# A change to a kernel

A Trainium2 kernel in Tile. Each change is traced through the code before it is run; then its result is given, and at the end why.

## The inputs

From the reference program:

~~~python
D_MODEL = 1024
BATCH = 1
SEQ = 256
DEPTH = 2
N_A_LAYERS = DEPTH // 2
N_B_LAYERS = DEPTH - N_A_LAYERS
CHUNK = 128
A_EXPAND = 2
A_WIDTH = A_EXPAND * D_MODEL
A_GROUPS = 16
A_GROUP_DIM = A_WIDTH // A_GROUPS
HEAD_DIM = 64
N_Q_HEADS = D_MODEL // HEAD_DIM
N_KV_HEADS = max(1, N_Q_HEADS // 8)
Q_PER_KV = N_Q_HEADS // N_KV_HEADS
B_WIDTH = N_Q_HEADS * HEAD_DIM
KV_WIDTH = N_KV_HEADS * HEAD_DIM
WINDOW = 128
ROPE_THETA = 10000.0
EPS = 1e-5
DEPTH_2 = 1
N_HEADS_NA = 8
N_HEADS_DIL = 8
D_NA = N_HEADS_NA * HEAD_DIM
D_DIL = N_HEADS_DIL * HEAD_DIM
D_MIX = D_NA + D_DIL
GRID_W = 64
NA_ROWS_MAX = 8
NA_COLS = 16
DIL_CONFIGS = ((128, 1), (512, 4), (2048, 16))
Q_BLOCK = 128
PEER_HEADS = 8
PEER_NKEYS = 128
PEER_N = PEER_NKEYS * PEER_NKEYS
PEER_DKEY = 256
PEER_TOPK = 16
PEER_TOKEN_BLOCK = 128
EPS_2 = 1e-6
_drawn_inputs = setup_inputs
def setup_inputs(seed=0):
    out = dict(first_inputs(seed))
    for name, value in second_inputs(seed + 1).items():
        if name != "x":
            out[name + "_2"] = value
    return out
def setup_inputs(seed=0):
    import zlib
    import numpy as np
    out = dict(_drawn_inputs(seed))
    spreads = {}
    factors = {'a_norm_g': 2.884,
     'a_ln_g': 7.664,
     'a_ln_b': 7.675,
     'a_bs': 3.901,
     'kv_norm_g': 5.844,
     'b_kv': 2.689,
     'b_norm_g': 5.599,
     'b_bq': 6.683,
     'b_sinks': 2.951,
     'norm1_g_2': 3.843,
     'na_rpb_2': 2.723,
     'out_norm_na_g_2': 60.495,
     'out_norm_dil_g_2': 57.524,
     'final_g_2': 22.632,
     'norm2_g_2': 15.012}
    for name, (base, spread) in spreads.items():
        noise = np.random.default_rng([zlib.crc32(name.encode()), seed]).standard_normal(out[name].shape)
        drawn = base * np.exp(spread * noise) if base else spread * noise
        out[name] = __import__('jax').numpy.asarray(drawn.astype(out[name].dtype))
    for name, factor in factors.items():
        out[name] = (out[name] * factor).astype(out[name].dtype)
    return out
~~~

## The kernel

This version passes the check below. Parts that the changes do not touch are left out, as marked.

~~~python
import math
from contextlib import ExitStack
import numpy as np
import concourse.bass as bass
import concourse.tile as tile
from concourse import mybir
from concourse._compat import with_exitstack
from concourse.masks import make_identity
import concourse._compat as _compat
def _warn_once_fixed(msg, *args, **kwargs):
    pass
_compat.warn_once_per_call_stack = _warn_once_fixed
_compat.log.warn_once_per_call_stack = _warn_once_fixed
try:
    import concourse.bass as _b
    _b.log.warn_once_per_call_stack = _warn_once_fixed
except Exception:
    pass
F32 = mybir.dt.float32
BF16 = mybir.dt.bfloat16
F32R = mybir.dt.float32r
I32 = mybir.dt.int32
U32 = mybir.dt.uint32
AF = mybir.ActivationFunctionType
OP = mybir.AluOpType
AX = mybir.AxisListType
PSUM = bass.MemoryType.PSUM
DRAM = bass.MemoryType.DRAM
P = 128
S = 256
D = 1024
NT = 2
EPS_A = 1e-5
EPS_B = 1e-6
RT_D = 1.0 / 32.0
BIG = 1e30
V_AN, V_KVN, V_BN, V_OG, V_C, V_BS, NV = 0, 8, 16, 24, 32, 40, 56
class Model:
    def __init__(self, ctx, tc, a, out):
        self.ctx, self.tc, self.nc, self.a, self.out = ctx, tc, tc.nc, a, out
        nc = self.nc
        self.C = ctx.enter_context(tc.tile_pool(name="const", bufs=1))
        self.SM = ctx.enter_context(tc.tile_pool(name="small", bufs=2))
        self.ST = ctx.enter_context(tc.tile_pool(name="stream", bufs=1))
        self.HP = ctx.enter_context(tc.tile_pool(name="hT", bufs=1))
        self.PP = ctx.enter_context(tc.tile_pool(name="psum", bufs=4, space=PSUM))
        self.DR = ctx.enter_context(tc.tile_pool(name="dram", bufs=1, space=DRAM))
# ... lines 48 to 58 left out
    POOL_B = 14
# ... lines 60 to 62 left out
    WARM = (11, 8, 4, 4)
    ENG_D = 15
    ENG_BO, ENG_C, ENG_CO = (15, 15), (15, 15, 15, 15, 15, 15), (15, 15)
    WQ_A, WQ_B = 4, 8
    def plan(self, units):
        self.units = units
        self.loaded = 0
        self.split_to = 0
        self.taken = 0
        self.raws, self.pairs = {}, {}
        new = lambda pool, j: tuple(pool.tile([P, 1024], F32R, name=f"{x}{j}") for x in ("hi", "lo"))
        self.free = [(new(self.ST, j), "") for j in range(self.HB)]
        self.free += [(new(self.ST2, j), "deep") for j in range(self.HB, self.HB + self.HB2)]
        self.held = {}
        self.frozen, self.later = False, []
    def more_pairs(self, pool, n):
        for j in range(n):
            pair = tuple(pool.tile([P, 1024], F32R, name=f"{x}x{j}") for x in ("hi", "lo"))
            self.free.append((pair, "once"))
    def load_to(self, n):
        while self.loaded < min(n, len(self.units)):
            src, na = self.units[self.loaded][:2]
            raw = self.ST.tile([P, 1024], F32, name="raw", tag="raw", bufs=self.RB)
            self.nc.sync.dma_start(raw.rearrange("p (a b) -> p a b", a=na), src)
            self.raws[self.loaded] = raw
            self.loaded += 1
    def pair_for(self, i):
        if i == len(self.units) - 1:
            return tuple(self.PV.tile([P, 1024], F32R, name=n, tag=n, bufs=1) for n in ("hi", "lo")), "once"
        for j, (pair, kind) in enumerate(self.free):
            if kind != "deep" or self.units[i][4]:
                return self.free.pop(j)
        return None
    def split_upto(self, n):
        nc = self.nc
        while self.split_to < min(n, len(self.units)) and not self.frozen:
# ... lines 99 to 106 left out
            raw = self.raws.pop(i)
            e = nc.gpsimd if eng == "pool" else nc.vector
            if scale is None:
                nc.scalar.activation(hi, raw, AF.Copy)
# ... lines 111 to 121 left out
    def ahead(self, base):
        for i in sorted(self.held):
            if i < base:
                pair, kind = self.held.pop(i)
                if kind != "once":
                    self.free.append((pair, kind))
        self.split_upto(len(self.units) - (0 if base >= len(self.units) - self.HB - 1 else 1))
    def thaw(self):
        for f in self.later:
            f()
        self.frozen, self.later = False, []
        self.ahead(0)
    def next_unit(self):
        i = self.taken
        self.taken += 1
        self.ahead(i)
        return self.pairs.pop(i)
    def take(self, n):
        i = self.taken
        self.taken += n
        self.ahead(i)
        assert self.split_to >= i + n
        return [self.pairs.pop(i + j) for j in range(n)], lambda j: self.ahead(i + j + 1)
    def defer(self, n, fn):
        self.due.append((self.clock + n, fn))
# ... lines 147 to 165 left out
    def drain_bg(self):
        while self.bg:
            assert self.bg[0]() is not False
            self.bg.pop(0)
    def drain_due(self):
        due, self.due = sorted(self.due, key=lambda q: q[0]), []
        for _, f in due:
            f()
    def warm(self, n):
        ps = self.o_tile()
        for _ in range(n):
            self.nc.tensor.matmul(ps[:, :384], self.spin[:, :P], self.spin, start=True, stop=True)
    def constants(self):
        nc, C, a = self.nc, self.C, self.a
        self.spin = C.tile([P, 384], BF16, name="spin")
        nc.vector.memset(self.spin, 1.0)
        self.warm(self.WARM[0])
        self.vec = C.tile([P, NV], F32, name="vec")
# ... lines 184 to 190 left out
        self.ident = C.tile([P, P], F32, name="ident")
        make_identity(nc, self.ident)
        self.ones = C.tile([P, P], F32R, name="ones")
        nc.vector.memset(self.ones.bitcast(F32), 1.0)
        self.mhalf = C.tile([P, 4], F32, name="mhalf")
        nc.gpsimd.memset(self.mhalf, -0.5)
        self.iota = C.tile([P, P], F32, name="iota")
        nc.gpsimd.iota(self.iota, pattern=[[1, P]], base=0, channel_multiplier=0,
                       allow_small_or_imprecise_dtypes=True)
    def rows(self, pool, name, n, tag=None):
        t = pool.tile([P, n], F32, name=name, tag=tag or name)
        src = self.a[name]
        self.nc.gpsimd.dma_start(t, bass.AP(tensor=src.tensor, offset=src.offset, ap=[[0, P], [1, n]]))
        return t
    def rstd(self, ss, n, eps):
        nc = self.nc
        m = ss.shape[1]
        v = self.SM.tile([P, m], F32, name="rs_v", tag=f"rs_v{m}")
        nc.gpsimd.tensor_scalar(v, ss, 1.0 / n, eps, op0=OP.mult, op1=OP.add)
        r = self.SM.tile([P, m], F32, name="rs_r", tag=f"rs_r{m}", bufs=4)
        nc.gpsimd.tensor_tensor(r, v, self.mhalf[:, :m], op=OP.pow)
        return r
    def rstd_of(self, s0, s1, eps):
        nc = self.nc
        m = s0.shape[1]
        v = self.SM.tile([P, m], F32, name="rs_v", tag=f"rs_v{m}")
        nc.vector.scalar_tensor_tensor(v, s0, eps, s1, op0=OP.add, op1=OP.add)
        r = self.SM.tile([P, m], F32, name="rs_r", tag=f"rs_r{m}", bufs=4)
        nc.gpsimd.tensor_tensor(r, v, self.mhalf[:, :m], op=OP.pow)
        return r
    def rstd2(self, s2, eps1, eps2):
        nc = self.nc
        m = self.SM.tile([P, 2], F32, name="rs_m", tag="rs_m")
        nc.vector.scalar_tensor_tensor(m[:, 0:1], s2[:, 0, 0:1], eps1, s2[:, 1, 0:1], op0=OP.add, op1=OP.add)
        nc.vector.tensor_tensor(m[:, 1:2], s2[:, 0, 1:2], s2[:, 1, 1:2], op=OP.add)
        nc.vector.scalar_tensor_tensor(m[:, 1:2], m[:, 0:1], eps2, m[:, 1:2], op0=OP.mult, op1=OP.add)
        r = self.SM.tile([P, 2], F32, name="rs_r12", tag="rs_r12", bufs=4)
        nc.gpsimd.tensor_tensor(r, m, self.mhalf[:, :2], op=OP.pow)
        return r[:, 0:1], r[:, 1:2]
    def sumsq(self, src, out_col, scale=1.0):
        nc = self.nc
        junk = self.SM.tile([P, src.shape[1]], BF16, name="junk", tag="junk", bufs=1)
        nc.scalar.activation(junk, src, AF.Square, scale=scale, accum_out=out_col)
    def transposes(self, src, kts, dst, scale=None, src_k0=0, bank=None):
        nc = self.nc
        hi, lo = dst
        def turn(k):
            ps = (bank or self.tr_tile)().rearrange("p (a b) -> p a b", a=2)
            for j in range(2):
                for t in range(NT):
                    kk = k + j - src_k0
                    nc.tensor.transpose(ps[:, j, t * P:(t + 1) * P], src[:, t, kk * P:(kk + 1) * P], self.ident)
            return ps
        if scale is None:
            for k in kts[::2]:
                ps = turn(k)
                nc.scalar.activation(hi[:, k:k + 2], ps, AF.Copy)
                nc.vector.tensor_tensor(lo[:, k:k + 2], ps, hi[:, k:k + 2].bitcast(F32), op=OP.subtract)
            return
        for k0 in kts[::4]:
            both = [(k, turn(k)) for k in (k0, k0 + 2)]
            for j in range(2):
                for k, ps in both:
                    sc = scale[:, k + j:k + j + 1]
                    nc.scalar.activation(hi[:, k + j], ps[:, j], AF.Copy, scale=sc)
                    nc.vector.scalar_tensor_tensor(lo[:, k + j], ps[:, j], sc, hi[:, k + j].bitcast(F32),
                                                   op0=OP.mult, op1=OP.subtract)
    def transposes_tok(self, src, t, dst):
        nc = self.nc
        hi, lo = dst
        ts = slice(t * P, (t + 1) * P)
        for g in range(2):
            ps = self.tr_tile()
            for j in range(4):
                k = 4 * g + j
                nc.tensor.transpose(ps[:, j * P:(j + 1) * P], src[:, k * P:(k + 1) * P], self.ident)
            gs, pv = slice(4 * g, 4 * g + 4), ps.rearrange("p (k t) -> p k t", k=4)
            nc.scalar.activation(hi[:, gs, ts], pv, AF.Copy)
            nc.vector.tensor_tensor(lo[:, gs, ts], pv, hi[:, gs, ts].bitcast(F32), op=OP.subtract)
    def modulate(self, dst, r, shift):
        for n in range(2):
            ns = slice(n * 512, (n + 1) * 512)
            self.nc.vector.scalar_tensor_tensor(dst[:, ns], dst[:, ns], r, shift[:, ns], op0=OP.mult, op1=OP.add)
    def mm3(self, out, l, r, start, stop, shared=False):
        nc = self.nc
        nc.tensor.matmul(out, l[0], r[0], start=start, stop=False, skip_group_check=shared)
        nc.tensor.matmul(out, l[0], r[1], start=False, stop=False, skip_group_check=shared)
        nc.tensor.matmul(out, l[1], r[0], start=False, stop=stop, skip_group_check=shared)
    def mm_tile(self):
        return self.PP.tile([P, 512], F32, name="mm", tag="mm")
    def tr_tile(self):
        return self.PP.tile([P, 512], F32, name="tr", tag="tr", bufs=3)
    def o_tile(self):
        return self.PP.tile([P, 512], F32, name="o", tag="o", bufs=1)
    def gemm(self, hT, k0=0, nk=8, width=512, ps=None, first=True, last=True, per=2):
        ps = ps or [self.mm_tile() for _ in range(NT)]
# ... lines 287 to 297 left out
    def gemm_by_tile(self, hT, parts, first, after, hold=False):
# ... lines 299 to 322 left out
    def wunits(self, w, col, k0=0, nk=8, per=2, width=512, scale=None, eng="dve"):
        res = []
        for u in range(nk // per):
            r0 = (k0 + u * per) * P
            res.append((w[r0:r0 + per * P, col:col + width].rearrange("(k p) n -> p k n", p=P), per,
                        None if scale is None else scale + k0 + u * per,
                        eng if isinstance(eng, str) else ("pool", "dve")[eng >> u & 1], True))
        return res
    def u_eng(self, b):
        return "pool" if b < self.POOL_B else "dve"
# ... lines 333 to 365 left out
    def ada_plan(self, silu=True):
        nc = self.nc
        self.silu_c = self.C.tile([P, 8], F32, name="silu_c")
        nc.scalar.activation(self.silu_c, self.vec[:, V_C:V_C + 8], AF.Silu)
        self.mods = {}
    def ada_pieces(self, pieces, tile, gtiles, pair=None):
# ... lines 372 to 374 left out
        def load(pc, k):
            raw[pc, k] = tile("ada", 2)
            nc.gpsimd.dma_start(raw[pc, k], a["ada_w"][k * P:(k + 1) * P, pc * 1024:(pc + 1) * 1024])
        def step(i):
            pc, k = seq[i]
            row = lambda n: bass.AP(tensor=a[n].tensor, offset=a[n].offset + (pc * D if n == "ada_b" else 0),
                                    ap=[[0, P], [1, D]])
            if k == 0:
                load(pc, 0)
                if pc in (1, 4):
                    nc.gpsimd.dma_start(gtiles[pc], row("norm1_g" if pc == 1 else "norm2_g"))
            if k == 5 and pc not in (2, 4):
                bias[pc] = tile("ada_b", 1) if pc == 5 else gtiles[2 if pc < 2 else 4]
                nc.gpsimd.dma_start(bias[pc], row("ada_b"))
            if k < 7:
                load(pc, k + 1)
# ... lines 391 to 399 left out
        def finish(pc):
            hi = lo = None
            if pair:
                hi, lo = pair()
                nc.scalar.activation(hi, acc[pc], AF.Copy)
                nc.gpsimd.tensor_tensor(lo, acc[pc], hi.bitcast(F32), op=OP.subtract)
            if pc not in bias:
                bias[pc] = tile("ada_acc", 1) if pair else tile("ada", 2)
                src = a["ada_b"]
                nc.gpsimd.dma_start(bias[pc], bass.AP(tensor=src.tensor, offset=src.offset + pc * D, ap=[[0, P], [1, D]]))
            self.defer(self.ADA_L if pair or pc == 4 else 0, lambda: product(pc, hi, lo, bias.pop(pc)))
        def product(pc, hi, lo, bias):
# ... lines 412 to 428 left out
    def block_a(self):
        nc, a = self.nc, self.a
        ctx = ExitStack()
        PA = ctx.enter_context(self.tc.tile_pool(name="pa", bufs=1))
        h, hT = self.h, self.hT
        self.load_to(self.RB)
        wsT = PA.tile([P, 16, P], F32, name="wsT")
        ln_g = PA.tile([P, 2048], F32, name="a_ln_g")
        ln_b = PA.tile([P, 2048], F32, name="a_ln_b")
        def late_loads():
            for t, n in ((ln_g, "a_ln_g"), (ln_b, "a_ln_b")):
                nc.gpsimd.dma_start(t, bass.AP(tensor=a[n].tensor, offset=a[n].offset, ap=[[0, P], [1, 2048]]))
            nc.gpsimd.dma_start(wsT, a["wsT"])
            nc.gpsimd.affine_select(wsT, wsT, pattern=[[0, 16], [1, P]], compare_op=OP.is_ge, fill=0.0,
                                    base=0, channel_multiplier=-1)
        self.defer(4, late_loads)
        self.ada_plan()
        tile = lambda n, b, t=F32: PA.tile([P, 1024], t, name=n, tag=n, bufs=b)
        pair = lambda: (tile("ada", 2, F32R), tile("ada", 2, F32R))
        self.gt = [self.G12.tile([P, D], F32, name=f"mod{i}") for i in range(3)]
        self.ada_units = self.ada_pieces((0, 1, 2), tile, dict(enumerate(self.gt)), pair)
        self.defer(8, lambda: setattr(self, "ada_rate", 0.5))
        self.transposes(h, list(range(self.T0)), hT, scale=self.vec[:, V_AN:V_AN + 8])
        self.warm(self.WARM[1])
        self.split_upto(1)
        self.transposes(h, list(range(self.T0, 8)), hT, scale=self.vec[:, V_AN:V_AN + 8])
        ss = self.SM.tile([P, NT], F32, name="ss", tag="ss")
        rsd = {}
        def stats_x():
            for t in range(NT):
                self.sumsq(h[:, t], ss[:, t:t + 1])
            rsd[0] = self.rstd(ss, D, EPS_A)
        self.defer(2, stats_x)
        v = PA.tile([P, NT, 2048], F32, name="v")
        stats = PA.tile([P, NT, 4, 6], F32, name="stats")
# ... lines 464 to 470 left out
        mv = PA.tile([P, NT, 2], F32, name="mv")
# ... lines 472 to 474 left out
        nmr = PA.tile([P, NT], F32, name="nmr")
        nc.vector.scalar_tensor_tensor(nmr, mv[:, :, 0], -1.0, lr, op0=OP.mult, op1=OP.mult)
        def ln_apply(c):
            cs = slice(c * 512, (c + 1) * 512)
            for t in range(NT):
                nc.scalar.activation(v[:, t, cs], v[:, t, cs], AF.Identity, scale=lr[:, t:t + 1], bias=nmr[:, t:t + 1])
            nc.vector.tensor_tensor(v[:, :, cs], v[:, :, cs], ln_g[:, None, cs].to_broadcast([P, NT, 512]), op=OP.mult)
            nc.vector.tensor_tensor(v[:, :, cs], v[:, :, cs], ln_b[:, None, cs].to_broadcast([P, NT, 512]), op=OP.add)
        ug = PA.tile([P, NT, 2048], F32, name="ug")
        yT = (PA.tile([P, 16, S], F32R, name="yThi"), PA.tile([P, 16, S], F32R, name="yTlo"))
# ... lines 485 to 487 left out
                g0 = c * 4 + g2 * 2
                ps = self.tr_tile()
                for j in range(2):
                    g = g0 + j
                    nc.tensor.matmul(ps[:, j * S:(j + 1) * S].rearrange("p (t d) -> p t d", t=NT), wsT[:, g, :],
                                     v[:, :, g * P:(g + 1) * P], start=True, stop=True)
                for j in range(2):
                    g = g0 + j
                    gs = slice(g * P, (g + 1) * P)
                    nc.vector.scalar_tensor_tensor(
                        ug[:, :, gs], ps[:, j * S:(j + 1) * S].rearrange("p (t d) -> p t d", t=NT), bs[:, g:g + 1],
                        ug[:, :, gs], op0=OP.add, op1=OP.mult)
        for c in range(4):
            self.defer(2, lambda c=c: ln_apply(c))
            ps = self.gemm(hT)
            sg = PA.tile([P, NT, 512], F32, name="sg", tag="sg", bufs=2)
            for t in range(NT):
                nc.scalar.activation(sg[:, t], ps[t], AF.Silu, scale=rs[:, t:t + 1])
            ps = self.gemm(hT)
            for t in range(NT):
                nc.vector.scalar_tensor_tensor(ug[:, t, c * 512:(c + 1) * 512], ps[t], rs[:, t:t + 1], sg[:, t],
                                               op0=OP.mult, op1=OP.mult)
            self.defer(1, lambda c=c: spatial(c))
            self.defer(3, lambda c=c: self.transposes(ug, list(range(4 * c, 4 * c + 4)), yT))
        self.ssb = self.SM.tile([P, 2, NT], F32, name="ssb", tag="ssb", bufs=1)
        for n in range(2):
            ps = self.gemm(yT, nk=16)
            for t in range(NT):
                ns = slice(n * 512, (n + 1) * 512)
                nc.vector.tensor_tensor(h[:, t, ns], h[:, t, ns], ps[t], op=OP.add)
                self.sumsq(h[:, t, ns], self.ssb[:, n, t:t + 1], RT_D)
            self.defer(1 + n, lambda n=n: self.transposes(h, list(range(4 * n, 4 * n + 4)), hT))
        assert not self.ada_units
        ctx.close()
    def attn(self, pool, items, qT, kT, v, bias, sink, osink, ready=lambda: True):
        nc = self.nc
        st = {}
        def score(i):
            tt, heads, kt = items[i]
            nk = len(kt) * P
            ps = self.tr_tile()
            pe = pool.tile([P, 512], F32, name="pe", tag="pe", bufs=3)
            key = "sum", tt, heads[0] // 8
            if key not in st:
                st[key] = pool.tile([P, 2, 8], F32, name="den", tag="den", bufs=3)
                st["min", key] = self.SM.tile([P, 8], F32, name="nm", tag="nm", bufs=3), []
            sm, (nm, seen) = st[key], st["min", key]
            for j, hd in enumerate(heads):
                js = slice(j * nk, (j + 1) * nk)
                nc.tensor.matmul(ps[:, js], qT(hd)[:, tt * P:(tt + 1) * P], kT(hd)[:, kt[0] * P:kt[0] * P + nk],
                                 start=True, stop=True)
            for j, hd in enumerate(heads):
                js = slice(j * nk, (j + 1) * nk)
                s = pool.tile([P, nk], F32, name="sc", tag="sc", bufs=4)
                nc.vector.tensor_tensor_reduce(s, ps[:, js], bias(hd, tt), scale=1.0,
                                               scalar=sink[:, hd:hd + 1] if sink is not None else BIG,
                                               op0=OP.add, op1=OP.min, accum_out=nm[:, hd % 8:hd % 8 + 1])
                nc.scalar.activation(pe[:, js], s, AF.Exp, scale=-1.0, bias=nm[:, hd % 8:hd % 8 + 1],
                                     accum_out=sm[:, 0, hd % 8:hd % 8 + 1])
                seen.append(hd)
            if sink is not None and len(seen) == 8:
                g0 = heads[0] // 8 * 8
                nc.vector.tensor_tensor(sm[:, 1], nm, sink[:, g0:g0 + 8], op=OP.subtract)
                nc.scalar.activation(sm[:, 1], sm[:, 1], AF.Exp)
            st[i] = pe
        def tr(i):
            tt, heads, kt = items[i]
            n = len(kt)
            ps = self.tr_tile()
            pe = st.pop(i)
            m = len(heads) * n
            for q in range(m):
                nc.tensor.transpose(ps[:, q * P:(q + 1) * P], pe[:, q * P:(q + 1) * P], self.ident)
            pT = pool.tile([P, 512], F32, name="pT", tag="pT", bufs=2)
            if i % 2:
                nc.vector.tensor_copy(pT[:, :m * P], ps[:, :m * P])
            else:
                nc.scalar.activation(pT[:, :m * P], ps[:, :m * P], AF.Copy)
            st[i] = pT
        def ov(i):
            tt, heads, kt = items[i]
            pT = st.pop(i)
            grp = heads[0] // 8
            if ("o", tt, grp) not in st:
                st["o", tt, grp] = self.o_tile()
            o = st["o", tt, grp]
            for j, hd in enumerate(heads):
                for q, kk in enumerate(kt):
                    c = j * len(kt) + q
                    nc.tensor.matmul(o[:, (hd % 8) * 64:(hd % 8 + 1) * 64], pT[:, c * P:(c + 1) * P], v(hd, kk),
                                     start=q == 0, stop=q == len(kt) - 1)
            if heads[-1] % 8 == 7:
                osink(tt, grp, st.pop(("o", tt, grp)), st.pop(("sum", tt, grp)))
        n = len(items)
        for i in range(n + 3):
            if i < n:
                self.bg.append(lambda i=i: score(i))
            if 0 <= i - 2 < n:
                self.bg.append(lambda i=i: tr(i - 2))
            if 0 <= i - 3 < n:
                self.bg.append(lambda i=i: ov(i - 3) if ready() else False)
    def block_b(self):
        nc, a = self.nc, self.a
        ctx = ExitStack()
        PB = ctx.enter_context(self.tc.tile_pool(name="pb", bufs=1))
        h, hT = self.h, self.hT
        rs = self.rstd_of(self.ssb[:, 0], self.ssb[:, 1], EPS_A)
        sub = ExitStack()
        AT = sub.enter_context(self.tc.tile_pool(name="ab", bufs=1))
        r1 = AT.tile([P, 512], F32, name="r1")
        r2 = AT.tile([P, 512], F32, name="r2")
        b_bq = self.rows(PB, "b_bq", 1024)
        b_kv = self.rows(PB, "b_kv", 256)
        rope = PB.tile([P, NT, 128], F32, name="rope")
        nc.gpsimd.dma_start(rope, a["rope"].rearrange("(t p) d -> p t d", p=P))
        nsink = self.rows(PB, "b_sinks", 16)
        mask = PB.tile([P, S], F32, name="mask")
        nc.gpsimd.memset(mask, 0.0)
        nc.gpsimd.affine_select(mask[:, :P], mask[:, :P], pattern=[[1, P]], compare_op=OP.is_gt, fill=BIG,
                                base=0, channel_multiplier=-1)
        nc.gpsimd.affine_select(mask[:, P:], mask[:, P:], pattern=[[-1, P]], compare_op=OP.is_ge, fill=BIG,
                                base=0, channel_multiplier=1)
        self.bias_tables(AT)
        fng = self.rows(PB, "final_norm_g", 1024)
        self.defer(5, lambda: nc.vector.tensor_scalar(nsink, nsink, -1.0, None, op0=OP.mult))
        q = PB.tile([P, NT, 1024], F32, name="q")
        qT = PB.tile([P, 8, S], F32, name="qT")
        kv = PB.tile([P, NT, 256], F32, name="kv")
        kd = PB.tile([P, NT, 2, 2, 64], F32, name="kd")
        kT = PB.tile([P, 2, S], F32, name="kT")
        def rotate(src, t, nh, dsts):
            w = nh * 64
            x = src.rearrange("p (h d) -> p h d", d=64)
            u1, u2 = r1[:, :w].rearrange("p (h d) -> p h d", d=64), r2[:, :w].rearrange("p (h d) -> p h d", d=64)
            cos, sin = rope[:, t, :64], rope[:, t, 64:]
            nc.vector.tensor_tensor(u1, x, cos[:, None, :].to_broadcast([P, nh, 64]), op=OP.mult)
            nc.vector.tensor_tensor(u2[:, :, :32], x[:, :, 32:], sin[:, None, :32].to_broadcast([P, nh, 32]), op=OP.mult)
            nc.vector.tensor_tensor(u2[:, :, 32:], x[:, :, :32], sin[:, None, 32:].to_broadcast([P, nh, 32]), op=OP.mult)
            for d in dsts:
                nc.vector.tensor_tensor(d, u1, u2, op=OP.add)
        def q_evac(c, ps):
            cs = slice(c * 512, (c + 1) * 512)
            for t in range(NT):
                nc.vector.scalar_tensor_tensor(q[:, t, cs], ps[t], rs[:, t:t + 1], b_bq[:, cs], op0=OP.mult, op1=OP.add)
        def q_rot(c):
            cs = slice(c * 512, (c + 1) * 512)
            for t in range(NT):
                rotate(q[:, t, cs], t, 8, [q[:, t, cs].rearrange("p (h d) -> p h d", d=64)])
        def q_tr(c):
            for k in range(4 * c, 4 * c + 4, 2):
                ps = self.tr_tile().rearrange("p (a b) -> p a b", a=2)
                for j in range(2):
                    for t in range(NT):
                        nc.tensor.transpose(ps[:, j, t * P:(t + 1) * P], q[:, t, (k + j) * P:(k + j + 1) * P], self.ident)
                nc.scalar.activation(qT[:, k:k + 2], ps, AF.Copy, scale=-0.125)
        q_evac(0, self.gemm(hT))
        ps = self.gemm(hT, per=4, width=256)
        for t in range(NT):
            nc.vector.scalar_tensor_tensor(kv[:, t], ps[t][:, :256], rs[:, t:t + 1], b_kv, op0=OP.mult, op1=OP.add)
            rotate(kv[:, t, :128], t, 2, [kd[:, t, :, 0], kd[:, t, :, 1]])
        def k_tr():
            ps = self.tr_tile().rearrange("p (a b) -> p a b", a=2)
            for n in range(2):
                for t in range(NT):
                    nc.tensor.transpose(ps[:, n, t * P:(t + 1) * P], kd[:, t, n].rearrange("p a d -> p (a d)"), self.ident)
            nc.vector.tensor_copy(kT, ps)
        y = q
        yT = (PB.tile([P, 8, S], F32R, name="yThi"), PB.tile([P, 8, S], F32R, name="yTlo"))
        sg = PB.tile([P, NT, 1024], F32, name="sgb")
        done, gated = set(), set()
        def o_evac(tt, grp, o, den):
            nc.vector.tensor_tensor(den[:, 0], den[:, 0], den[:, 1], op=OP.add)
            nc.vector.reciprocal(den[:, 0], den[:, 0])
            gs = slice(grp * 512, (grp + 1) * 512)
            yo = y[:, tt, gs]
            nc.vector.tensor_tensor(yo.rearrange("p (h d) -> p h d", d=64), o.rearrange("p (h d) -> p h d", d=64),
                                    den[:, 0][:, :, None].to_broadcast([P, 8, 64]), op=OP.mult)
            done.add((tt, grp))
            gate(grp)
        def gate(grp):
            if not {(0, grp), (1, grp), ("g", grp)} <= done or grp in gated:
                return
            gated.add(grp)
            gs = slice(grp * 512, (grp + 1) * 512)
            nc.vector.tensor_tensor(y[:, :, gs], y[:, :, gs], sg[:, :, gs], op=OP.mult)
            self.defer(1, lambda: self.transposes(y, list(range(4 * grp, 4 * grp + 4)), yT))
        items = []
        for grp in range(2):
            items += [(0, list(range(8 * grp + i, 8 * grp + 8, 2)), [0]) for i in range(2)]
            items += [(1, [8 * grp + i, 8 * grp + i + 2], [0, 1]) for i in (0, 1, 4, 5)]
        kTv = lambda hd: kT[64 * (hd % 2):64 * (hd % 2) + 64, hd // 8]
        qTv = lambda hd: qT[64 * (hd % 2):64 * (hd % 2) + 64, hd // 2]
        vv = lambda hd, kk: kv[:, kk, 128 + 64 * (hd // 8):128 + 64 * (hd // 8) + 64]
        bb = lambda hd, tt: mask if tt else mask[:, P:]
        def start():
            self.attn(AT, items, qTv, kTv, vv, bb, nsink, o_evac)
            self.rate = self.RATE_B
        q_rot(0)
        self.defer(1, k_tr)
        self.defer(2, lambda: q_tr(0))
        self.defer(3, start)
        q_evac(1, self.gemm(hT))
        q_rot(1)
        self.defer(2, lambda: q_tr(1))
        for c in range(2):
            ps = self.gemm(hT)
            for t in range(NT):
                nc.scalar.activation(sg[:, t, c * 512:(c + 1) * 512], ps[t], AF.Silu, scale=rs[:, t:t + 1])
            done.add(("g", c))
            gate(c)
        ps = [self.gemm(yT, nk=4, last=False) for n in range(2)]
        self.drain_bg()
        self.drain_due()
        sub.close()
        self.more_pairs(ctx.enter_context(self.tc.tile_pool(name="xb", bufs=1)), 3)
        hf = qT.rearrange("p k t -> p (k t)").rearrange("p (t d) -> p t d", t=NT)
        s2 = [self.SM.tile([P, 2, 2], F32, name="s2", tag="s2") for _ in range(NT)]
        self.xn = xn = sg
        half = lambda n: slice(n * 512, (n + 1) * 512)
        rr = {}
        def add(t, n):
            nc.vector.tensor_tensor(h[:, t, half(n)], h[:, t, half(n)], ps[n][t], op=OP.add)
            self.sumsq(h[:, t, half(n)], s2[t][:, n, 0:1], RT_D)
        def weigh(t, n):
            nc.vector.tensor_tensor(hf[:, t, half(n)], h[:, t, half(n)], fng[:, half(n)], op=OP.mult)
        def pre(t, n):
            self.sumsq(hf[:, t, half(n)], s2[t][:, n, 1:2], RT_D)
            nc.vector.tensor_tensor(xn[:, t, half(n)], hf[:, t, half(n)], self.gt[1][:, half(n)], op=OP.mult)
            if n:
                rr[t] = self.rstd2(s2[t], EPS_A, EPS_B)
                self.later.append(lambda: nc.scalar.activation(h[:, t], hf[:, t], AF.Copy, scale=rr[t][0]))
        def after(t, n):
            if (t, n) == (1, 1):
                self.warm(self.WARM[2])
                self.transposes_tok(xn[:, 0], 0, hT)
                pre(1, 0)
            add(t, n)
            if (t, n) == (1, 0):
                self.modulate(xn[:, 0], rr[0][1], self.gt[0])
            weigh(t, n)
            if (t, n) != (1, 0):
                pre(t, n)
            if (t, n) == (1, 1):
                self.modulate(xn[:, 1], rr[1][1], self.gt[0])
        self.gemm_by_tile(yT, [(ps[n], 4, 2) for n in range(2)], False, after, True)
        self.PBctx = ctx
    def bias_tables(self, pool):
        nc, a = self.nc, self.a
        nam = pool.tile([P, 64], F32, name="nam")
        nc.gpsimd.dma_start(nam, a["na_mask"])
        flip = pool.tile([P, P], F32, name="flip")
        nc.gpsimd.memset(flip, 0.0)
        for base in (-63, -191):
            nc.gpsimd.affine_select(flip, flip, pattern=[[1, P]], compare_op=OP.not_equal, fill=1.0,
                                    base=base, channel_multiplier=1)
        rpb = a["rpb"]
        rev = {}
        def load(t):
            rev[t] = pool.tile([P, 4, 8, 64], F32, name="rev", tag="rev", bufs=1)
            for r in range(2):
                nc.gpsimd.dma_start(
                    rev[t][r * 64:(r + 1) * 64].rearrange("p j h c -> p (j h) c"),
                    bass.AP(tensor=rpb.tensor, offset=rpb.offset + (7 - 2 * t - r) * 8 * 127,
                            ap=[[1, 64], [127, 32], [1, 64]]))
        def put(t, g):
            ps = self.tr_tile()
            nc.tensor.matmul(ps.rearrange("p (h j c) -> p h j c", h=2, j=4), flip,
                             rev[t][:, :, 2 * g:2 * g + 2, :].rearrange("p j h c -> p h j c"), start=True, stop=True)
            nc.vector.tensor_tensor(self.nab[:, t, 2 * g:2 * g + 2].rearrange("p h (j c) -> p (h j) c", j=4),
                                    nam[:, None, :].to_broadcast([P, 8, 64]),
                                    ps.rearrange("p (a c) -> p a c", c=64), op=OP.subtract)
            if g == 3 and t == 0:
                load(1)
        load(0)
        for t in range(NT):
            for g in range(4):
                self.defer(self.FLIP + 6 * t + g, lambda t=t, g=g: put(t, g))
    def block_c(self):
        nc, a = self.nc, self.a
        x1, hT, xn = self.h, self.hT, self.xn
        psv = [self.mm_tile() for _ in range(NT)]
        def after_v(t, i):
            if t == 0:
                self.transposes_tok(xn[:, 1], 1, hT)
                self.thaw()
        self.gemm_by_tile(hT, [(psv, 0, 4)], True, after_v)
        self.PBctx.close()
        ctx = ExitStack()
        PC = ctx.enter_context(self.tc.tile_pool(name="pc", bufs=1))
        tile_ = lambda n, b: PC.tile([P, 1024], F32, name=n, tag=n, bufs=b)
        self.ada_units = self.ada_pieces((3, 4), tile_, {3: self.gt[0], 4: self.gt[1]})
        self.defer(self.ADA_0, lambda: setattr(self, "ada_rate", self.ADA_C))
        sub = ExitStack()
        AT = sub.enter_context(self.tc.tile_pool(name="ac", bufs=1))
        dib = AT.tile([P, NT, 8, S], F32, name="dib")
        self.defer(self.DIB, lambda: nc.gpsimd.dma_start(dib, a["dil"].rearrange("(t p) h k -> p t h k", p=P)))
        qkT = PC.tile([P, 4, 4, S], F32, name="qkT")
        vs = PC.tile([P, 2, NT, 512], F32, name="vs")
        for t in range(NT):
            nc.vector.tensor_copy(vs[:, 0, t], psv[t])
        def proj_T(slot, scale):
            ps = [self.mm_tile() for _ in range(2)]
            for u in range(4):
                hi, lo = self.next_unit()
                for j in range(2):
                    k = 2 * u + j
                    for c in range(4):
                        cs = slice(j * 512 + c * P, j * 512 + (c + 1) * P)
                        o = ps[c // 2][:, (c % 2) * S:(c % 2 + 1) * S]
                        self.mm3(o, (hi[:, cs], lo[:, cs]), (hT[0][:, k], hT[1][:, k]), k == 0 and c % 2 == 0,
                                 k == 7 and c % 2 == 1, shared=True)
                self.tick()
            for i in range(2):
                dst = qkT[:, slot, 2 * i:2 * i + 2]
                nc.scalar.activation(dst, ps[i].rearrange("p (a b) -> p a b", a=2), AF.Copy, scale=scale)
        yo = PC.tile([P, NT, 1024], F32, name="yo")
        yT = (PC.tile([P, 8, S], F32R, name="yThi"), PC.tile([P, 8, S], F32R, name="yTlo"))
        og = self.vec[:, V_OG:V_OG + 8]
        def o_evac(slot):
            def f(tt, grp, o, den):
                nc.vector.reciprocal(den[:, 0], den[:, 0])
                dst = yo[:, tt, slot * 512:(slot + 1) * 512]
                nc.vector.tensor_tensor(dst.rearrange("p (h d) -> p h d", d=64), o.rearrange("p (h d) -> p h d", d=64),
                                        den[:, 0][:, :, None].to_broadcast([P, 8, 64]), op=OP.mult)
                ss = self.SM.tile([P, 1], F32, name="ss1", tag="ss1", bufs=4)
                self.sumsq(dst, ss)
                rs = self.rstd(ss, 512, EPS_B)
                nc.vector.tensor_scalar(dst, dst, rs, None, op0=OP.mult)
                if tt == 1:
                    self.defer(self.O_LAG, lambda: turn(slot))
            return f
        vs_ready = []
        turned = []
        def turn(slot):
            self.transposes(yo, list(range(4 * slot, 4 * slot + 4)), yT, scale=og,
                            bank=None if slot else self.mm_tile)
            turned.append(slot)
        def run_attn(slot, bias, rate):
            items = [(t, [i, i + 2], [0, 1]) for t in range(NT) for i in (0, 1, 4, 5)]
            half = lambda hd: slice(64 * (hd % 2), 64 * (hd % 2) + 64)
            self.attn(AT, items, lambda hd: qkT[half(hd), 2 * slot, hd // 2], lambda hd: qkT[half(hd), 2 * slot + 1, hd // 2],
                      lambda hd, kk: vs[:, slot, kk, hd * 64:(hd + 1) * 64], lambda hd, tt: bias[:, tt, hd], None,
                      o_evac(slot), lambda: slot == 0 or vs_ready)
            self.rate = rate
        proj_T(0, -0.125)
        proj_T(1, 1.0)
        run_attn(0, self.nab, self.RATE_C1)
        proj_T(2, -0.125)
        proj_T(3, 1.0)
        run_attn(1, dib, self.RATE_C1)
        ps = self.gemm(hT)
        for t in range(NT):
            nc.vector.tensor_copy(vs[:, 1, t], ps[t])
        vs_ready.append(1)
        self.rate = self.RATE_C2
        while not turned:
            self.tick()
        ps = [self.gemm(yT, nk=4, last=False) for n in range(2)]
        self.drain_bg()
        self.drain_due()
        assert not self.ada_units
        sub.close()
        self.more_pairs(ctx.enter_context(self.tc.tile_pool(name="xc", bufs=1)), 3)
        s1 = [self.SM.tile([P, 2], F32, name="s1", tag="s1") for _ in range(NT)]
        self.x2d = self.DR.tile([S, D], F32, name="x2d")
        tmp, rr = {}, {}
        xm = qkT.rearrange("p s k t -> p (s k t)")[:, :2 * D].rearrange("p (t d) -> p t d", t=NT)
        half = lambda n: slice(n * 512, (n + 1) * 512)
        def gate(t, n):
            tmp[t, n] = PC.tile([P, 512], F32, name="x2t", tag="x2t", bufs=2)
            nc.vector.tensor_tensor(tmp[t, n], ps[n][t], self.gt[2][:, half(n)], op=OP.mult)
        def add(t, n):
            nc.vector.tensor_tensor(x1[:, t, half(n)], x1[:, t, half(n)], tmp[t, n], op=OP.add)
        def pre(t, n):
            self.sumsq(x1[:, t, half(n)], s1[t][:, n:n + 1], RT_D)
            nc.vector.tensor_tensor(xm[:, t, half(n)], x1[:, t, half(n)], self.gt[1][:, half(n)], op=OP.mult)
            if n:
                rr[t] = self.rstd_of(s1[t][:, 0:1], s1[t][:, 1:2], EPS_B)
        def after(t, n):
            if (t, n) == (1, 1):
                self.warm(self.WARM[3])
                self.transposes_tok(xm[:, 0], 0, hT)
                pre(1, 0)
            gate(t, n)
            if (t, n) == (1, 0):
                self.modulate(xm[:, 0], rr[0], self.gt[0])
            add(t, n)
            if (t, n) != (1, 0):
                pre(t, n)
            if n:
                nc.scalar.dma_start(self.x2d[t * P:(t + 1) * P, :], x1[:, t])
            if (t, n) == (1, 1):
                self.modulate(xm[:, 1], rr[1], self.gt[0])
        self.gemm_by_tile(yT, [(ps[n], 4, 2) for n in range(2)], False, after, True)
        self.wq_first = [self.mm_tile() for _ in range(NT)]
        def after_q(t, i):
            if t == 0:
                self.transposes_tok(xm[:, 1], 1, hT)
                self.thaw()
        self.gemm_by_tile(hT, [(self.wq_first, 0, 4)], True, after_q)
        ctx.close()
    def wq_mm(self, o, u, c):
        for k in range(8):
            ks = slice(k * P, (k + 1) * P)
            self.mm3(o[:, c], (u[0][:, ks], u[1][:, ks]), (self.hT[0][:, k, c], self.hT[1][:, k, c]), k == 0, k == 7)
    def peer(self):
        nc, a, hT = self.nc, self.a, self.hT
        ctx = ExitStack()
        PE_ = ctx.enter_context(self.tc.tile_pool(name="pg", bufs=1))
        G = PE_.tile([P, P, S], F32, name="G")
        ctx2 = ExitStack()
        PR = ctx2.enter_context(self.tc.tile_pool(name="pr", bufs=1))
        i50 = self.iota[:, :50]
        scb = G[:, 112:128, :].rearrange("p b t -> p (b t)").rearrange("p (h t q n) -> p h t q n", h=8, t=NT, q=2)
        scratch = G[:, 88:112, :].rearrange("p b t -> p (b t)")
        used = [0]
        def carve(*shape):
            n = int(np.prod(shape))
            r = scratch[:, used[0]:used[0] + n]
            used[0] += n
            assert used[0] <= 24 * S
            if len(shape) == 1:
                return r
            names = "abcd"[:len(shape)]
            return r.rearrange(f"p ({' '.join(names)}) -> p {' '.join(names)}", **dict(zip(names, shape)))
        tv = carve(NT, 8, 2, 16)
        ti = carve(NT, 8, 2, 16).bitcast(U32)
        skT = carve(2, P)
        nc.scalar.dma_start(skT, a["skT"])
        qts = [carve(2, S) for _ in range(3)]
        qn = G[:, 84:88, :].rearrange("p b t -> p (b t)").rearrange("p (t n) -> p t n", t=NT)
        slotT = PR.tile([P, 3, S], F32, name="slotT")
        wks = [carve(P), carve(P)]
        tif, cv, ci, eq = carve(8, 2, 16), carve(8, 50), carve(8, 50), carve(16, 50)
        bv, bjf, ids, g_ = carve(8, 16), carve(8, 16), carve(8, 16), carve(8, 16)
        idf, idi = carve(2, P), carve(2, P).bitcast(I32)
        def scores(hd, qs):
            ps = self.tr_tile()
            for t in range(NT):
                for p_ in range(2):
                    c = (t * 2 + p_) * P
                    nc.tensor.matmul(ps[:, c:c + P], qs[:, p_, t * P:(t + 1) * P], skT[:, p_], start=True, stop=True)
            nc.scalar.activation(scb[:, hd], ps.rearrange("p (t q n) -> p t q n", t=NT, q=2), AF.Copy)
        def top16(vals, tvo, tio, n):
            wks.append(wks.pop(0))
            wk = wks[0][:, :n]
            nc.vector.max(tvo[:, 0:8], vals)
            nc.vector.max_index(tio[:, 0:8], tvo[:, 0:8], vals)
            nc.vector.match_replace(wk, tvo[:, 0:8], vals, -3e38)
            nc.vector.max(tvo[:, 8:16], wk)
            nc.vector.max_index(tio[:, 8:16], tvo[:, 8:16], wk)
        def route_part(hd, t, p_):
            top16(scb[:, hd, t, p_], tv[:, t, hd, p_], ti[:, t, hd, p_], P)
        RT = {}
        def cands(t):
            nc.vector.tensor_copy(tif, ti[:, t])
            nc.vector.tensor_scalar(tif[:, :, 0], tif[:, :, 0], 128.0, None, op0=OP.mult)
            for dst, s0, s1 in ((cv, tv[:, t, :, 0], tv[:, t, :, 1]), (ci, tif[:, :, 0], tif[:, :, 1])):
                off = 0
                for i in range(8):
                    n = 16 // (i + 1)
                    nc.vector.tensor_tensor(dst[:, :, off:off + n], s0[:, :, i:i + 1].to_broadcast([P, 8, n]),
                                            s1[:, :, :n], op=OP.add)
                    off += n
                nc.vector.tensor_tensor(dst[:, :, 42:50], s0[:, :, 8:16], s1[:, :, 0:1].to_broadcast([P, 8, 8]), op=OP.add)
            RT[t] = PR.tile([P, 8, 16], U32, name="bj", tag="bj")
        def best(t, hd):
            top16(cv[:, hd], bv[:, hd], RT[t][:, hd], 50)
        def best_ids(t, hd):
            nc.vector.tensor_copy(bjf[:, hd], RT[t][:, hd])
            nc.vector.tensor_tensor(eq, i50[:, None, :].to_broadcast([P, 16, 50]),
                                    bjf[:, hd][:, :, None].to_broadcast([P, 16, 50]), op=OP.is_equal)
            nc.vector.tensor_tensor(eq, eq, ci[:, hd][:, None, :].to_broadcast([P, 16, 50]), op=OP.mult)
            nc.vector.tensor_reduce(ids[:, hd], eq, axis=AX.X, op=OP.add)
        def gates(t):
# ... lines 963 to 965 left out
            sm = PR.tile([P, 8], F32, name="gs", tag="gs")
# ... lines 967 to 974 left out
        def gates_T(t):
            ps = self.tr_tile()
            ts = slice(t * P, (t + 1) * P)
            for j, src in enumerate((idf[:, 0], idf[:, 1], g_.rearrange("p h k -> p (h k)"))):
                nc.tensor.transpose(ps[:, j * P:(j + 1) * P], src, self.ident)
            nc.vector.tensor_copy(slotT[:, :, ts], ps[:, :3 * P].rearrange("p (j n) -> p j n", j=3))
        state = {"tok": 0, "blk": 0, "step": 0, "credit": 0.0}
        groups = list(range(0, S, 4))
        ohs, gps = {}, {}
        def g_onehots(t0):
            o = PR.tile([P, 4, P], F32, name="oh", tag="oh", bufs=2)
            og = PR.tile([P, 4, P], F32, name="ohg", tag="ohg", bufs=2)
            for j in range(4):
                t = t0 + j
                nc.vector.tensor_scalar(o[:, j], self.iota, slotT[:, 1, t:t + 1], None, op0=OP.is_equal)
                nc.vector.tensor_scalar(og[:, j], self.iota, slotT[:, 0, t:t + 1], slotT[:, 2, t:t + 1],
                                        op0=OP.is_equal, op1=OP.mult)
            ohs[t0] = (o, og)
        def g_product(t0):
            gps[t0] = ps = self.tr_tile()
            o, og = ohs.pop(t0)
            for j in range(4):
                nc.tensor.matmul(ps[:, j * P:(j + 1) * P], o[:, j], og[:, j], start=True, stop=True)
        def g_store(t0):
            src = gps.pop(t0).rearrange("p (t b) -> p b t", t=4)
            nb = state["blk"]
            if nb:
                nc.vector.tensor_tensor(G[:, :nb, t0:t0 + 4], G[:, :nb, t0:t0 + 4], src[:, :nb], op=OP.mult)
            if nb < P:
                nc.scalar.activation(G[:, nb:, t0:t0 + 4], src[:, nb:], AF.Copy)
            state["tok"] = t0 + 4
        ups = {}
        def u_store(b):
            o = ups.pop(b)
            nt = state["tok"]
            if nt:
                ge = PR.tile([P, S], F32, name="ge", tag="ge", bufs=2)
                nc.scalar.activation(ge[:, :nt], o[:, :nt], AF.Gelu)
                nc.vector.tensor_tensor(G[:, b, :nt], ge[:, :nt], G[:, b, :nt], op=OP.mult)
            if nt < S:
                nc.scalar.activation(G[:, b, nt:], o[:, nt:], AF.Gelu)
            state["blk"] = b + 1
# ... lines 1017 to 1043 left out
        W = {}
        def wsplit(b):
            if b >= P:
                return
            pool, bufs = (PV, 3) if b else (PE_, 1)
            hi = pool.tile([P, S], F32R, name="whi", tag="whi", bufs=bufs)
            lo = pool.tile([P, S], F32R, name="wlo", tag="wlo", bufs=bufs)
            nc.scalar.activation(hi, G[:, b], AF.Copy)
            nc.vector.tensor_tensor(lo, G[:, b], hi.bitcast(F32), op=OP.subtract)
            W[b] = (hi, lo)
# ... lines 1054 to 1056 left out
        def q_turn(hd):
            ps = self.tr_tile().rearrange("p (a b) -> p a b", a=2)
            for j in range(2):
                for t in range(NT):
                    cs = slice((2 * hd + j) * P, (2 * hd + j + 1) * P)
                    nc.tensor.transpose(ps[:, j, t * P:(t + 1) * P], qn[:, t, cs], self.ident)
            nc.scalar.activation(qts[hd % 3], ps, AF.Copy)
        def q_done(hd, n):
            self.defer(n, lambda: scores(hd, qts[hd % 3]))
            for t in range(NT):
                for p_ in range(2):
                    self.bg.append(lambda t=t, p_=p_: route_part(hd, t, p_))
# ... lines 1069 to 1101 left out
        PV = self.PV = ctx.enter_context(self.tc.tile_pool(name="pv", bufs=1))
        ys = [[self.mm_tile() for _ in range(2)] for _ in range(NT)]
        def v_mm(t, n, w, v, b):
            ts, ns = slice(t * P, (t + 1) * P), slice(n * 512, (n + 1) * 512)
            self.mm3(ys[t][n], (w[0][:, ts], w[1][:, ts]), (v[0][:, ns], v[1][:, ns]), b == 0, b == P - 1)
# ... lines 1107 to 1111 left out
        def tile_(n, bufs):
            spare[n].append(spare[n].pop(0))
            return spare[n][0]
        last = 3
        wsplit(1)
        for b in range(P - last):
# ... lines 1118 to 1123 left out
            if b == 40:
                src = a["final_g"]
                nc.gpsimd.dma_start(fg, bass.AP(tensor=src.tensor, offset=src.offset, ap=[[0, P], [1, D]]))
                nc.gpsimd.dma_start(x2, self.x2d.rearrange("(t p) d -> p t d", p=P))
                self.ada_units = self.ada_pieces([5], tile_, {5: g2}, lambda: [
                    PV.tile([P, 1024], F32R, name=n, tag=n, bufs=1) for n in ("hi", "lo")])
# ... lines 1130 to 1135 left out
        for t in range(NT):
            s3 = self.SM.tile([P, 2], F32, name="s1", tag="s1")
            for n in range(2):
# ... lines 1139 to 1143 left out
                self.sumsq(x2[:, t, c], s3[:, n:n + 1], RT_D)
                eng = nc.vector if t and n else nc.gpsimd
                eng.tensor_tensor(xf[:, t, c], x2[:, t, c], fg[:, c], op=OP.mult)
            rs = self.rstd_of(s3[:, 0:1], s3[:, 1:2], EPS_B)
# ... lines 1148 to 1155 left out
    def run(self):
        tc = self.tc
        with tc.tile_pool(name="resid", bufs=1) as self.R, tc.tile_pool(name="g12", bufs=1) as self.G12, \
                tc.tile_pool(name="stream2", bufs=1) as self.ST2:
            self.plan(self.all_units())
            self.h = self.R.tile([P, NT, D], F32, name="h")
            self.constants()
            self.hT = (self.HP.tile([P, 8, S], F32R, name="hThi"), self.HP.tile([P, 8, S], F32R, name="hTlo"))
            self.block_a()
            with tc.tile_pool(name="tables", bufs=1) as T:
                self.nab = T.tile([P, NT, 8, S], F32, name="nab")
# ... lines 1167 to 1170 left out
def model_kernel(ctx, tc, args, out):
    Model(ctx, tc, args, out).run()
# ... lines 1173 to 1188 left out
def _layout(inp):
    f = {k: np.ascontiguousarray(np.asarray(v)) for k, v in inp.items()}
    col = lambda v: v.reshape(-1, P).T
    ada_b = f["ada_b_2"][0].reshape(6, 1024)
# ... lines 1193 to 1208 left out
    r.update(_tables())
    return {k: np.ascontiguousarray(v) for k, v in r.items()}
def kernel(**inputs):
    import concourse.bacc as _bacc
    from concourse.bass_utils import run_bass_kernel_spmd as _run
    arrays = _layout(inputs)
    nc = _bacc.Bacc("TRN2", target_bir_lowering=False, num_devices=1)
    args = {k: nc.dram_tensor(f"in_{k}", v.shape, mybir.dt.from_np(v.dtype), kind="ExternalInput").ap()
            for k, v in arrays.items()}
    out = nc.dram_tensor("out_0", (1, S, D), F32, kind="ExternalOutput").ap()
    with tile.TileContext(nc) as tc:
        model_kernel(tc, args, out.rearrange("b s d -> (b s) d"))
    r = _run(nc, [{f"in_{k}": v for k, v in arrays.items()}], core_ids=[0])
    return r.results[0]["out_0"]
~~~

## The check

Each version is built for the chip and then run in the instruction-level simulator with its race detector on. The run must end, and the outputs must be finite and agree with the reference within bounds. A version can fail by a data race, a semaphore race, a deadlock, NaN or inf, wrong values, a read of memory that it has not written, or a refusal by the build. The simulator fills memory that was never written with NaN and refuses most reads of bytes that still belong to an earlier tile. Tile gives a tile its slot at its first write; tiles of one tag take their slots in the order in which the code first writes them, while other ready work may be reordered; a deadlock over slots is found when the kernel is built.

## Change 1, to the kernel above

~~~diff
--- before.py
+++ after.py
@@ -673,8 +673,8 @@
             self.defer(1, lambda: self.transposes(y, list(range(4 * grp, 4 * grp + 4)), yT))
         items = []
         for grp in range(2):
-            items += [(0, list(range(8 * grp + i, 8 * grp + 8, 2)), [0]) for i in range(2)]
-            items += [(1, [8 * grp + i, 8 * grp + i + 2], [0, 1]) for i in (0, 1, 4, 5)]
+            items += [(0, list(range(8 * grp + 4 * i, 8 * grp + 4 * i + 4)), [0]) for i in range(2)]
+            items += [(1, [8 * grp + i, 8 * grp + i + 1], [0, 1]) for i in (0, 2, 4, 6)]
         kTv = lambda hd: kT[64 * (hd % 2):64 * (hd % 2) + 64, hd // 8]
         qTv = lambda hd: qT[64 * (hd % 2):64 * (hd % 2) + 64, hd // 2]
         vv = lambda hd, kk: kv[:, kk, 128 + 64 * (hd // 8):128 + 64 * (hd // 8) + 64]
@@ -823,7 +823,7 @@
                             bank=None if slot else self.mm_tile)
             turned.append(slot)
         def run_attn(slot, bias, rate):
-            items = [(t, [i, i + 2], [0, 1]) for t in range(NT) for i in (0, 1, 4, 5)]
+            items = [(t, [i, i + 1], [0, 1]) for t in range(NT) for i in (0, 2, 4, 6)]
             half = lambda hd: slice(64 * (hd % 2), 64 * (hd % 2) + 64)
             self.attn(AT, items, lambda hd: qkT[half(hd), 2 * slot, hd // 2], lambda hd: qkT[half(hd), 2 * slot + 1, hd // 2],
                       lambda hd, kk: vs[:, slot, kk, hd * 64:(hd + 1) * 64], lambda hd, tt: bias[:, tt, hd], None,
~~~

### Trace

1. The hunks.
- Hunk 1 (`block_b`): `items` are regrouped from same-parity heads ([0,2,4,6], [0,2], ...) to consecutive heads ([0,1,2,3], [4,5,6,7], [0,1], [2,3], ...). This touches the `tr` PSUM tile in `score`, the partition ranges of `qTv`/`kTv`, the columns of `pe` and `pT`, the `o` tile, `nm` and `den`.
- Hunk 2 (`run_attn` in `block_c`): the same regrouping, to [0,1], [2,3], [4,5], [6,7] per t. It touches `qkT[half(hd), ...]`, `vs` and the same tiles.

2. Counts and shapes. Block B has 2 + 4 items per group, 12 in all, as before. For tt=0, `kt=[0]` gives nk=128, and 4 heads fill `ps[:, 0:512]`. For tt=1, nk=256, and 2 heads fill `ps[:, 0:512]`. Block C has 8 items of 2 × 256 columns in each `run_attn` call. `m = len(heads) * n` is 4 everywhere. No tile changes size and no tag is allocated more often, so slot use is unchanged.

3. Are all heads covered, and does `osink` fire at the right item?
- grp 0, tt=0: [0,1,2,3], [4,5,6,7]. grp 1, tt=1: [8,9], [10,11], [12,13], [14,15].
- `heads[-1] % 8 == 7` holds only for the last item of each (tt, grp): [4..7], [6,7], [12..15], [14,15].
- `len(seen) == 8` is reached on that same item, and `heads[0] // 8` still names the group.
- `bias(hd, tt)`, `sink[:, hd:hd + 1]` and `nm[:, hd % 8:hd % 8 + 1]` are all indexed by `hd`, so the arithmetic per head is the same.

4. Does the new order break accumulation in `o`? Each head writes `o[:, (hd % 8) * 64:(hd % 8 + 1) * 64]` with `start=q == 0, stop=q == len(kt) - 1`, with q as the inner loop. Item [0,1] runs head 0 with q=0,1 and then head 1 with q=0,1. Each group closes before the next `start` clears the bank's bits, and that clear leaves the data in place. The operands `pT[:, c * P:(c + 1) * P]` and `v(hd, kk)` span all 128 partitions, so no row tiling occurs here.

5. Are the reads of `qT` still after their writes? The first item of grp 0 now reads `qT[.., 0]` and `qT[.., 1]`, a subset of slabs 0 to 3, which `q_tr(0)` writes at defer 2, ahead of `start` at defer 3. Item 6, the first of grp 1, reads slabs 4 and 5, where the old item read 4 to 7. Every item reads within its own group's slabs, and the group boundary stays at item 6. In block C, `proj_T` writes both slots before `run_attn` is called. The pacing is in `tick`, which is left out and is not guessed at.

6. The score matmuls, operand by operand. The line is `nc.tensor.matmul(ps[:, js], qT(hd)[:, tt * P:(tt + 1) * P], kT(hd)[...], start=True, stop=True)` with `qTv = qT[64 * (hd % 2):64 * (hd % 2) + 64, hd // 2]`. The contraction is K=64, on partitions 0–63 for an even head and 64–127 for an odd head. The Trainium skill ("TensorE: Matmul & The Clock Gate") states that the row tile follows the start partition of the operands, and that matmuls in distinct row groups run concurrently, starting a few nanoseconds apart.

7. Do two row tiles now write one bank? `ps = self.tr_tile()` is [128, 512] fp32, 2048 bytes per partition, exactly one bank.
- Old item 0, heads [0,2,4,6]: all four matmuls use rows 0–63, a single row tile.
- New item 0: head 0 uses rows 0–63 and writes bytes 0–511, head 1 uses rows 64–127 and writes bytes 512–1023, head 2 is back on rows 0–63, and head 3 is on rows 64–127.
- Middle item [2,3], tt=1: rows 0–63 write columns 0–255 and rows 64–127 write columns 256–511.
- The last item, [14,15], has the same pattern.
- M=128, so each matmul writes all four quadrants of the bank.

8. Does anything separate them? The first `for j, hd in enumerate(heads)` loop issues the matmuls back to back, and the readers come in the second loop. The matmuls write disjoint columns, neither reads the other's output, and only TensorE queue order lies between them. The Trainium skill ("PSUM — Partial Sum Buffer") states that different row tiles must not access one bank at the same time and that software has to synchronise them. It reports the collision error for such writes at four or more fp32 columns, and these writes have 128 or 256. In-order start and completion do not prevent overlap in time. The pair of writes is an unguarded PSUM bank conflict.

9. Hunk 2 repeats it. `half(0)` is 0:64 and `half(1)` is 64:128, and item [0,1] writes columns 0–255 and 256–511 of one `tr` bank. All 16 items of the two `run_attn` calls mix parities.

10. Weighing. Values, slot counts and write-before-read order hold (steps 2 to 5). The one fault is structural and present in every item. It is met first in block B, item 0, between the matmuls of head 0 and head 1. The operands remain legal in shape and engine, so a build refusal is less likely than a report at run time. The forecast is a failure by PSUM bank conflict between row tiles, a data race.

Verdict before the run: it fails with a data race (chance of passing: 10 in 100).

### Result

The version failed with a data race.

~~~text
PsumBankConflict: PSUM bank conflict (core 0): PE WRITE(tr_1904) and the earlier PE WRITE(tr_1904) both use PSUM bank 2, partitions 0-31, and nothing orders them: the earlier instruction is PE instruction #1045 and engine PE is only synchronized with PE instructions through #1031. PSUM collision: two Tensor Engine matmuls from different row tiles (stationary operands at SBUF partitions 0 and 64, tiling mode 64x128) write the same PSUM bank quadrant (partitions 0-127 and 0-127) without ordering. The PE array runs different row tiles of one tiling mode concurrently; on trn2 this is NRT error 1004 (PSUM_COLLISION) at 4 or more fp32 columns per matmul and silently wrong sums at 1-2 columns.
Prior Instruction I-1908 :  PE Matmult wait:S[Activation_49]>=148 out=[dt.float32@tr_1904_set:[[512, 128], [1, 128]]] in=[dt.float32@kT_1639_set:[[512, 64], [1, 128]], dt.float32@qT_1636_set:[[2048, 64], [1, 128]]] start_tensor_calc=True stop_tensor_calc=True tile_size=(64, 128) tile_position=(0, 0) 
Current Instruction I-1909 :  PE Matmult out=[dt.float32@tr_1904_set+128:[[512, 128], [1, 128]]] in=[dt.float32@kT_1639_set+32768:[[512, 64], [1, 128]], dt.float32@qT_1636_set+131072:[[2048, 64], [1, 128]]] start_tensor_calc=True stop_tensor_calc=True tile_size=(64, 128) tile_position=(64, 0) 
~~~

## Trying a fix

Steps 7 and 8 found this: I-1908 is head 0 at `tile_position=(0, 0)`, and I-1909 is head 1 at (64, 0), writing `tr_1904_set+128` in bank 2. A repair must give each parity its own PSUM tile; one edit in `score` covers both regrouped lists.

~~~diff
--- before.py
+++ after.py
@@ -526,5 +526,5 @@
             tt, heads, kt = items[i]
             nk = len(kt) * P
-            ps = self.tr_tile()
+            ps = [self.tr_tile() for _ in range(2)]
             pe = pool.tile([P, 512], F32, name="pe", tag="pe", bufs=3)
             key = "sum", tt, heads[0] // 8
@@ -535,10 +535,10 @@
             for j, hd in enumerate(heads):
                 js = slice(j * nk, (j + 1) * nk)
-                nc.tensor.matmul(ps[:, js], qT(hd)[:, tt * P:(tt + 1) * P], kT(hd)[:, kt[0] * P:kt[0] * P + nk],
+                nc.tensor.matmul(ps[hd % 2][:, js], qT(hd)[:, tt * P:(tt + 1) * P], kT(hd)[:, kt[0] * P:kt[0] * P + nk],
                                  start=True, stop=True)
             for j, hd in enumerate(heads):
                 js = slice(j * nk, (j + 1) * nk)
                 s = pool.tile([P, nk], F32, name="sc", tag="sc", bufs=4)
-                nc.vector.tensor_tensor_reduce(s, ps[:, js], bias(hd, tt), scale=1.0,
+                nc.vector.tensor_tensor_reduce(s, ps[hd % 2][:, js], bias(hd, tt), scale=1.0,
                                                scalar=sink[:, hd:hd + 1] if sink is not None else BIG,
                                                op0=OP.add, op1=OP.min, accum_out=nm[:, hd % 8:hd % 8 + 1])
~~~

Even heads write one `tr` tile and odd heads the other, so each live bank sees one row tile; slot reuse waits for the vector reads. Both tiles are written in every item, and only written columns are read. The new risk is slots: `score` needs two of the three `tr` slots, but its reads follow within the same call, as with `both` in `transposes`. PSUM stays at 4 + 3 + 1 = 8 banks. A pass is likely. Chance of passing: 92 in 100.

The patched version passed the check.

The pass confirms that splitting parities over two banks removes the conflict; the patched version was not run on a chip. The patch cures the fault and keeps both regrouped lists. "A repair must give each parity its own PSUM tile" is too strong: a wait between the row tiles would also order them. The price is two of three `tr` slots per `score`. No run tested hunk 2 alone.

## Why change 1 failed

The rule is that two row tiles of one tiling mode may not write one bank and quadrant unsynchronised. The message and the Trainium skill ("PSUM — Partial Sum Buffer") agree on it. The passing kernel protected the score matmuls by same-parity items such as [0,2,4,6]. A chip would be harmed: the message gives NRT error 1004 at four or more columns, and these writes have 128 or 256.

The trace in hindsight. Steps 7 and 8 decided it, and both hold. The message settles step 10's doubt: a report at run time, no build refusal.

Step 5 left the pacing to `tick`, unprinted, so the order of `q_tr(1)` before item 6 was not shown, although step 10 counts it as held. The patched version keeps the regrouped lists and passed, which bears that order out.

Step 9 follows from the code, but its conflict was never run: the failing run stopped in block B, and the patched version no longer has it.

To carry over. When a change regroups which heads share a PSUM tile, list the start partition of each matmul's operands. Matmuls from different row tiles of one tiling mode, such as those with K=64 and M=128 starting at partitions 0 and 64, must not write one bank and quadrant with only queue order between them.
